# Second-layer output projection seeded with the scaled residual in PSUM, with wider score matmuls and per-tag tracking of fully written banks

A Trainium2 kernel in Tile, reviewed for correctness before it was run.

## The reference

~~~python
import math
import jax, jax.numpy as jnp
from jax import lax
import numpy as np
D_MODEL = 1024
BATCH = 1
SEQ = 256
DEPTH = 2
N_MIXERS = 2
HEAD_DIM = 64
N_MIX_HEADS = 12
W_MIX = N_MIX_HEADS * HEAD_DIM
N_MEM_HEADS = 4
W_MEM = N_MEM_HEADS * HEAD_DIM
N_MEM = 256
GMLP_CHUNK = 128
MOBA_BLOCK = 256
MOBA_TOPK = 3
MOBA_Q_BLOCK = 64
D_FF = int(math.ceil(8 * D_MODEL / 3 / 256) * 256)
ALPHA = (2.0 * DEPTH) ** 0.25
BETA = (8.0 * DEPTH) ** -0.25
LN_EPS = 1e-5
kernel_name = "hybrid_gmlp_moba_memxattn_deepnorm"
def layer_norm(x, g, b):
    xf = x.astype(jnp.float32)
    mu = jnp.mean(xf, axis=-1, keepdims=True)
    var = jnp.mean(jnp.square(xf - mu), axis=-1, keepdims=True)
    y = (xf - mu) * lax.rsqrt(var + LN_EPS)
    return (y * g.astype(jnp.float32) + b.astype(jnp.float32)).astype(x.dtype)
def gmlp_mixer(u, v, ln_g, ln_b, w_s, b_s):
    B, S, _ = u.shape
    u = jax.nn.gelu(u)
    v = layer_norm(jax.nn.gelu(v), ln_g, ln_b)
    vc = v.reshape(B, S // GMLP_CHUNK, GMLP_CHUNK, N_MIX_HEADS, HEAD_DIM)
    causal = jnp.tril(jnp.ones((GMLP_CHUNK, GMLP_CHUNK), w_s.dtype))
    w = w_s * causal[None]
    sv = jnp.einsum('gts,bcsgd->bctgd', w, vc) + b_s.T[None, None, :, :, None]
    return u * sv.reshape(B, S, W_MIX)
def moba_attention(q, k, v):
    B, S, H, dh = q.shape
    n_blk = -(-S // MOBA_BLOCK)
    Sp = n_blk * MOBA_BLOCK
    pad = ((0, 0), (0, Sp - S), (0, 0), (0, 0))
    qh = jnp.pad(q, pad).transpose(0, 2, 1, 3)
    kb = jnp.pad(k, pad).transpose(0, 2, 1, 3).reshape(B, H, n_blk, MOBA_BLOCK, dh)
    vb = jnp.pad(v, pad).transpose(0, 2, 1, 3).reshape(B, H, n_blk, MOBA_BLOCK, dh)
    k_mean = jnp.mean(kb.astype(jnp.float32), axis=3)
    topk = min(MOBA_TOPK, n_blk)
    scale = dh ** -0.5
    b_idx = jnp.arange(B)[:, None, None, None]
    h_idx = jnp.arange(H)[None, :, None, None]
    def one_query_block(c):
        start = c * MOBA_Q_BLOCK
        qc = lax.dynamic_slice_in_dim(qh, start, MOBA_Q_BLOCK, axis=2)
        j = start // MOBA_BLOCK
        blk_s = jnp.einsum('bhqd,bhnd->bhqn', qc.astype(jnp.float32), k_mean)
        blk_s = jnp.where(jnp.arange(n_blk) < j, blk_s, -jnp.inf)
        _, sel = lax.top_k(blk_s, topk)
        valid = jnp.arange(topk) < j
        k_sel = kb[b_idx, h_idx, sel]
        v_sel = vb[b_idx, h_idx, sel]
        s_sel = jnp.einsum('bhqd,bhqnkd->bhqnk', qc, k_sel).astype(jnp.float32) * scale
        s_sel = jnp.where(valid[:, None], s_sel, -jnp.inf)
        k_own = lax.dynamic_index_in_dim(kb, j, axis=2, keepdims=False)
        v_own = lax.dynamic_index_in_dim(vb, j, axis=2, keepdims=False)
        s_own = jnp.einsum('bhqd,bhkd->bhqk', qc, k_own).astype(jnp.float32) * scale
        q_pos = start + jnp.arange(MOBA_Q_BLOCK)
        k_pos = j * MOBA_BLOCK + jnp.arange(MOBA_BLOCK)
        s_own = jnp.where(k_pos[None, :] <= q_pos[:, None], s_own, -jnp.inf)
        s_all = jnp.concatenate(
            [s_sel.reshape(B, H, MOBA_Q_BLOCK, topk * MOBA_BLOCK), s_own], axis=-1)
        p = jax.nn.softmax(s_all, axis=-1)
        p_sel = p[..., :topk * MOBA_BLOCK].reshape(B, H, MOBA_Q_BLOCK, topk, MOBA_BLOCK)
        p_own = p[..., topk * MOBA_BLOCK:]
        out = (jnp.einsum('bhqnk,bhqnkd->bhqd', p_sel.astype(v.dtype), v_sel)
               + jnp.einsum('bhqk,bhkd->bhqd', p_own.astype(v.dtype), v_own))
        return out
    outs = lax.map(one_query_block, jnp.arange(Sp // MOBA_Q_BLOCK))
    out = outs.transpose(1, 2, 0, 3, 4).reshape(B, H, Sp, dh)
    return out.transpose(0, 2, 1, 3)[:, :S]
def memory_cross_attention(q_mem, mem, w_kv):
    B, S, _ = q_mem.shape
    q = q_mem.reshape(B, S, N_MEM_HEADS, HEAD_DIM)
    kv = mem @ w_kv
    k, v = jnp.split(kv, 2, axis=-1)
    k = k.reshape(B, -1, N_MEM_HEADS, HEAD_DIM)
    v = v.reshape(B, -1, N_MEM_HEADS, HEAD_DIM)
    s = jnp.einsum('bshd,bmhd->bhsm', q, k).astype(jnp.float32) * HEAD_DIM ** -0.5
    p = jax.nn.softmax(s, axis=-1).astype(v.dtype)
    return jnp.einsum('bhsm,bmhd->bshd', p, v).reshape(B, S, W_MEM)
def swiglu(x, w_in, w_out):
    g, u = jnp.split(x @ w_in, 2, axis=-1)
    return (jax.nn.silu(g) * u) @ w_out
def setup_inputs(seed: int = 0) -> dict:
    key = jax.random.key(seed)
    ks = jax.random.split(key, 16)
    n_a = (DEPTH + 1) // 2
    n_b = DEPTH // 2
    D = D_MODEL
    nrm = jax.random.normal
    f32 = jnp.float32
    return {
        "x": nrm(ks[0], (BATCH, SEQ, D), f32),
        "mem": nrm(ks[1], (BATCH, N_MEM, D), f32),
        "a_w_in": nrm(ks[2], (n_a, D, 2 * W_MIX + W_MEM), f32) * D ** -0.5,
        "a_ln_v_g": 1.0 + 0.02 * nrm(ks[3], (n_a, W_MIX), f32),
        "a_ln_v_b": 0.02 * nrm(ks[4], (n_a, W_MIX), f32),
        "a_w_s": nrm(ks[5], (n_a, N_MIX_HEADS, GMLP_CHUNK, GMLP_CHUNK), f32) * GMLP_CHUNK ** -0.5,
        "a_b_s": 1.0 + 0.1 * nrm(ks[6], (n_a, N_MIX_HEADS, GMLP_CHUNK), f32),
        "b_w_in": nrm(ks[7], (n_b, D, 3 * W_MIX + W_MEM), f32) * D ** -0.5,
        "w_mem_kv": nrm(ks[8], (DEPTH, D, 2 * W_MEM), f32) * D ** -0.5,
        "w_mix_out": nrm(ks[9], (DEPTH, W_MIX + W_MEM, D), f32) * (W_MIX + W_MEM) ** -0.5 * BETA,
        "ln_mix_g": 1.0 + 0.02 * nrm(ks[10], (DEPTH, D), f32),
        "ln_mix_b": 0.02 * nrm(ks[11], (DEPTH, D), f32),
        "w_ffn_in": nrm(ks[12], (DEPTH, D, 2 * D_FF), f32) * D ** -0.5,
        "w_ffn_out": nrm(ks[13], (DEPTH, D_FF, D), f32) * D_FF ** -0.5 * BETA,
        "ln_ffn_g": 1.0 + 0.02 * nrm(ks[14], (DEPTH, D), f32),
        "ln_ffn_b": 0.02 * nrm(ks[15], (DEPTH, D), f32),
    }
def reference(x, mem, a_w_in, a_ln_v_g, a_ln_v_b, a_w_s, a_b_s, b_w_in, w_mem_kv,
              w_mix_out, ln_mix_g, ln_mix_b, w_ffn_in, w_ffn_out, ln_ffn_g, ln_ffn_b):
    B, S, _ = x.shape
    for i in range(DEPTH):
        li = i // N_MIXERS
        if i % N_MIXERS == 0:
            h = x @ a_w_in[li]
            u, v, q_mem = jnp.split(h, [W_MIX, 2 * W_MIX], axis=-1)
            mix = gmlp_mixer(u, v, a_ln_v_g[li], a_ln_v_b[li], a_w_s[li], a_b_s[li])
        else:
            h = x @ b_w_in[li]
            q, k, v, q_mem = jnp.split(h, [W_MIX, 2 * W_MIX, 3 * W_MIX], axis=-1)
            shp = (B, S, N_MIX_HEADS, HEAD_DIM)
            mix = moba_attention(q.reshape(shp), k.reshape(shp), v.reshape(shp)).reshape(B, S, W_MIX)
        mem_out = memory_cross_attention(q_mem, mem, w_mem_kv[i])
        sub = jnp.concatenate([mix, mem_out], axis=-1) @ w_mix_out[i]
        x = layer_norm(ALPHA * x + sub, ln_mix_g[i], ln_mix_b[i])
        x = layer_norm(ALPHA * x + swiglu(x, w_ffn_in[i], w_ffn_out[i]), ln_ffn_g[i], ln_ffn_b[i])
    return x
_drawn_inputs = setup_inputs
def setup_inputs(seed=0):
    import zlib
    import numpy as np
    out = dict(_drawn_inputs(seed))
    spreads = {}
    factors = {'a_ln_v_g': 99.127, 'a_ln_v_b': 97.308, 'a_b_s': 9.893, 'mem': 3.043, 'w_mem_kv': 2.908}
    for name, (base, spread) in spreads.items():
        noise = np.random.default_rng([zlib.crc32(name.encode()), seed]).standard_normal(out[name].shape)
        drawn = base * np.exp(spread * noise) if base else spread * noise
        out[name] = __import__('jax').numpy.asarray(drawn.astype(out[name].dtype))
    for name, factor in factors.items():
        out[name] = (out[name] * factor).astype(out[name].dtype)
    return out
~~~

## The kernel before

This version passed the check below.

Parts that the change does not touch are left out, as marked.

~~~python
import numpy as np
import concourse.bass as bass
import concourse.tile as tile
from concourse import mybir
from concourse.masks import make_identity
F32 = mybir.dt.float32
F32R = mybir.dt.float32r
BF16 = mybir.dt.bfloat16
AF = mybir.ActivationFunctionType
ALU = mybir.AluOpType
AX = mybir.AxisListType
PSUM = bass.MemoryType.PSUM
P = 128
D = 1024
T = 256
KT = D // P
W_MIX = 768
W_MEM = 256
HD = 64
D_FF = 2816
PIECES = ((0, 512), (512, 1024))
LAST_PIECES = ((512, 768), (0, 512), (768, 1024))
PASSES = ((0, 0), (0, 1), (1, 0))
WARM = 28
RAW_BUFS = 6
HALF_BUFS = 13
NFF = D_FF // 256
ALPHA = 4.0 ** 0.25
EPS = 1e-5
NEG = -1e30
PLANS = ((("R", 0), ("S", 1), ("S", 3), ("S", 5), ("S", 7), ("S", 9)),) * 2
PRODUCTS = ("M1", "M5", "M2", "M6", "M3", "M7", "M4")
OPERAND = {"M1": ("11", None), "M5": ("11", "12"), "M2": ("21", None), "M3": ("22", None),
           "M6": ("11", "22"), "M7": ("12", "22"), "M4": ("21", "11")}
LOADED = ("M7",)
FIRST_LOADED = {"s1_1": ("M5", "M7")}
MOVED = ("M4",)
TAGS = {"11": "gb", "21": "vbig"}
VALUE = {"M1": ("11", None), "M2": ("21", None), "M5": ("11", "12"), "M6": ("11", "22"), "M3": ("22", None),
         "M7": ("12", "22"), "M4": ("23", "11")}
VALUE_STEPS = (("t", 0, 1), ("bv", "M1", 0), ("bv", "M1", 1), ("bv", "M2", 0), ("t", 1, 0), ("bv", "M2", 1), ("t", 1, 1), ("qm1",), ("qk0", 0), ("bv", "M5", 0), ("bv", "M5", 1), ("qk0", 1), ("bv", "M3", 0), ("bv", "M3", 1), ("qk1", 0), ("bv", "M6", 0), ("bv", "M6", 1), ("qk1", 1), ("bv", "M7", 0), ("bv", "M7", 1), ("qk2", 0), ("bv", "M4", 0), ("bv", "M4", 1))
# ... lines 42 to 97 left out
OFFS = {}
# ... lines 99 to 102 left out
W_TOTAL = _o
class View:
    def __init__(self, root, ap, chain=()):
        self.root, self.ap, self.chain = root or self, ap, chain
    def __getitem__(self, k):
# ... lines 108 to 145 left out
class Buffer(View):
    def __init__(self, pool, space, tag, bufs, shape, dtype, name):
        n = 1
        for s in shape[1:]:
            n *= s
        ap = space[:P * n].rearrange("(p n) -> p n", p=P)
        if len(shape) > 2:
            names = "abcd"[:len(shape) - 1]
            ap = ap.rearrange(f"p ({' '.join(names)}) -> p {' '.join(names)}", **dict(zip(names, shape[1:])))
        super().__init__(None, ap)
        self.pool, self.tag, self.bufs, self.dims, self.dtype, self.name = pool, tag, bufs, list(shape), dtype, name
        self.psum, self.whole = pool == "ps", False
        self.tile, self.log, self.slot, self.left, self.last, self.used = None, [], None, 0, 0.0, {}
class Op:
    def __init__(self, n, engine, name, args, kw):
        self.n, self.engine, self.name, self.args, self.kw = n, engine, name, args, kw
        out = kw["out"] if "out" in kw else args[0]
        views = [v for v in [*args, *kw.values()] if isinstance(v, View)]
        self.writes = [v for v in (out, kw.get("accum_out")) if isinstance(v, View)]
        self.reads = [v for v in views if not any(v is w for w in self.writes)]
        self.before, self.after, self.opens = {}, [], []
        self.late, self.other, self.bytes = None, None, 0
        ap = (self.writes or self.reads)[0].ap
        self.rows = ap.offset // ap.ap[0][0], ap.ap[0][1]
        self.cost()
    def calls(self):
        return {o.engine: o for o in (self, self.other) if o}
    def cost(self):
        w = max([v.width() for v in self.writes + self.reads] or [1])
        e, n = self.engine, self.name
        psum = any(v.root.psum for v in self.writes + self.reads)
        if n == "dma_start":
            v = (self.writes or self.reads)[0]
            self.bytes = 4 * v.ap.ap[0][1] * v.width()
            self.hold, self.lat = (1000 if e == "gpsimd" else 450), 0
        elif e == "tensor":
            w = self.args[2].width() if n == "matmul" else P
            f32 = n == "matmul" and self.args[2].root.dtype == F32
            self.hold = max(104, (w + 32) / 2.4) if not f32 else 0.85 * w
            self.lat = (205 + 0.36 * w if n == "matmul" else 273) if not f32 else self.hold + 280
            if self.args[1].ap.ap[0][1] == HD:
                self.hold /= 2
        elif e == "vector":
            fast = n == "tensor_scalar_mul" and w > 8
            self.lat = 225 + 0.48 * w if fast else 152 + 1.042 * w
            if n == "scalar_tensor_tensor" and not psum:
                self.lat += 57
            self.hold = self.lat - 82
        elif e == "scalar":
            self.lat = 190 + 0.842 * w + (90 if "accum_out" in self.kw else 0) - (35 if psum else 0)
            self.hold = self.lat - 98 + (100 if "accum_out" in self.kw else 0)
        else:
            self.lat = self.hold = 985 if w < 8 else 300 + 1.4 * w
class Wire:
    HARD, SOFT, BOTH, LANES = ((7000, 300), (30000, 370), (1e12, 428)), 223, (155, 123), 8
    SPARE, SKEW = (1600, 2000), 2000
    def __init__(self):
        self.now, self.hard, self.soft, self.sent = 0.0, [], [], []
    def lane(self):
# ... lines 205 to 234 left out
class Plan:
    ENGINES = ("tensor", "vector", "scalar", "gpsimd", "sync")
    STAGES = ((0, 250, 300, 200), (128000, 75, 0, 100), (180000, 250, 300, 200), (228000, 250, 300, 0), (237000, 0, 300, 0), (295000, 75, 700, 100))
    def __init__(self, nc, pools, space):
        self.nc, self.pools, self.space, self.ops, self.trials = nc, pools, space, [], []
        for e in self.ENGINES:
            setattr(self, e, self.Recorder(self, e))
    class Recorder:
        def __init__(self, plan, engine):
            self.plan, self.engine = plan, engine
        def __getattr__(self, name):
            return lambda *a, **k: self.plan.add(self.engine, name, a, k)
    def buffer(self, pool, shape, dtype, tag, name, bufs=1):
        return Buffer(pool, self.space, tag, bufs, shape, dtype, name)
    def add(self, engine, name, args, kw):
        op = Op(len(self.ops), engine, name, args, kw)
        self.ops.append(op)
# ... lines 252 to 267 left out
    def copy(self, out, src):
        return self.either(("scalar", "copy", (out, src), {}), ("vector", "tensor_copy", (out, src), {}))
    def scale(self, out, src, by):
        self.either(("scalar", "activation", (out, src, AF.Identity), {"scale": by}),
                    ("vector", "tensor_scalar_mul", (out, src, by), {}))
# ... lines 273 to 318 left out
    def simulate(self, stages):
# ... lines 320 to 338 left out
        for op in self.ops:
            for b in op.roots:
                if b.tile is None:
                    t = tags.setdefault(b.tag, {"queue": [], "slots": [(None, i) for i in range(b.bufs)]})
                    if b not in t["queue"]:
                        t["queue"].append(b)
        pe = [op for op in self.ops if op.engine == "tensor"]
        ip = 0
        wire = Wire()
# ... lines 348 to 351 left out
        out = []
        def free_at(x):
            b = x[0]
            return max([b.last] + [o.sure for o in b.moves]) if b else 0.0
        def turn(op, e):
            return max([0.0] + [t + 35 for b in op.roots if b.psum for e2, t in b.used.items() if e2 != e])
        def opening(op, e):
            t0 = max([at[op.n], turn(op, e)] + [o.sure for o in op.moves])
            if op.engine == "sync":
                t0 = max(t0, wire.lane())
            for b in op.roots:
                if b.slot is not None or b.tile is not None:
                    continue
                t = tags[b.tag]
                i = t["queue"].index(b)
                need = i + 1 if len(t["slots"]) > i else 0
                if not need:
                    return None
                fit = [x for x in t["slots"] if not b.whole or x[1] in whole]
                if not fit:
                    return None
                t0 = max(t0, min(map(free_at, fit)))
            return t0
        def hope(op, memo, depth):
            if op in memo:
                return memo[op]
            t = max([at[op.n]] + [o.sure for o in op.moves if o in gone])
            if waiting[op.n]:
                for o in op.before.values():
                    if o in gone:
                        continue
                    if o.engine == "tensor":
                        s = free["tensor"] + o.due - pe[ip].due
                    elif depth == 0 or o.name == "dma_start":
                        t = 1e12
                        break
# ... lines 388 to 392 left out
        while len(out) < len(self.ops):
            while stages and ip < len(pe) and pe[ip].due >= stages[0][0]:
                _, slip, idle, margin = stages.pop(0)
            best, again = None, False
            for e in self.ENGINES:
                if e == "tensor":
                    if ip == len(pe) or waiting[pe[ip].n]:
                        continue
                    cands = [pe[ip]]
                else:
                    cands = ready[e]
                c = [(max(free[e], t), op) for op in cands for t in (opening(op, e),) if t is not None]
                if not c:
                    continue
# ... lines 407 to 412 left out
                if e in by_late:
# ... lines 414 to 417 left out
                    for o2 in u[head[e]:head[e] + 40]:
                        if o2.late >= op.late:
                            break
                        if o2 in gone or not waiting[o2.n] or t + hold <= o2.late + lost - margin:
                            continue
                        r = hope(o2, memo, 4)
# ... lines 424 to 429 left out
                    if soon:
# ... lines 431 to 434 left out
                        elif r + o2.hold + hold < op.late + lost and r - busy[e] < idle + hold - op.calls()[e].hold:
                            free[e] = r
                            again = True
                            break
                if best is None or t < best[0]:
                    best = (t, op, e)
            if again:
                continue
            t, op, e = best
            gone.add(op)
            op.call = op.calls()[e]
            if e == "scalar" and op.name == "activation" and op.args[2] not in (AF.Identity, table):
                table = op.args[2]
                t += 1283
            if e in by_late:
# ... lines 450 to 452 left out
                rows[e] = op.rows, t + op.call.lat
            if e == "tensor" and t > free[e] + 1:
                t += 95
            op.start = t
            if e == "tensor":
                ip += 1
                if ip > 1:
                    lost += t - free[e]
            else:
                for e2 in op.calls():
                    ready[e2].remove(op)
            free[e] = busy[e] = t + op.call.hold
            op.opens = [b for b in op.roots if b.slot is None and b.tile is None]
            for b in op.opens:
                q = tags[b.tag]
                q["queue"].remove(b)
                fit = [(free_at(x), x[1], x) for x in q["slots"] if not b.whole or x[1] in whole]
                if b.psum:
                    fit = [x for x in fit if x[0] <= t and x[1] not in whole] or fit
                s = min(fit, key=lambda x: x[:2])[2]
                q["slots"].remove(s)
                b.slot = s[1]
            if e == "tensor" and (op.name == "transpose" or op.kw["start"]):
                b = op.writes[0].root
                full = op.writes[0].width() == 512 and op.writes[0].ap.ap[0][1] == P
                if b.tag == "mm":
                    (whole.add if full else whole.discard)(b.slot)
            if op.name == "dma_start":
                wire.issue(op, t)
                end = 0
            else:
                op.end = end = t + op.call.lat
            out.append(op)
            for o in op.after:
                if op.name != "dma_start":
                    same = o.engine == e == "tensor"
                    at[o.n] = max(at[o.n], t + op.call.hold if same else end + self.reach(o))
                waiting[o.n] -= 1
                if not waiting[o.n] and o.engine != "tensor":
                    for e2 in o.calls():
                        ready[e2].append(o)
            for b in op.roots:
                b.left -= 1
                b.last = max(b.last, end + 35)
                b.used[e] = end
                if op.name == "dma_start":
                    b.moves.append(op)
                if not b.left and b.slot is not None:
                    tags[b.tag]["slots"].append((b, b.slot))
        return out, lost
    def emit(self):
        def real(x):
            return x.real() if isinstance(x, View) else x
        for op in self.order():
            for b in op.opens:
                b.tile = self.pools[b.pool].tile(b.dims, b.dtype, tag=f"{b.tag}_{b.slot}", name=b.name, bufs=1)
            c = op.call
            getattr(getattr(self.nc, c.engine), c.name)(*map(real, c.args), **{k: real(v) for k, v in c.kw.items()})
class Stream:
    def __init__(self, nc, tile, wflat, split, first):
        self.nc, self.tile, self.wflat, self.split = nc, tile, wflat, split
        self.units, self.keys = weight_units(), weight_halves()
# ... lines 515 to 533 left out
    def load_ahead(self):
        while self.loaded < len(self.units):
# ... lines 536 to 548 left out
            raw = self.tile("raw", [P, 2048], F32, "raw", f"raw_{name}", RAW_BUFS)
# ... lines 550 to 552 left out
    def make(self):
# ... lines 554 to 572 left out
        hl = self.tile("spl", [P, 2, 1024], F32R, "spl", "spl_" + "_".join(map(str, key)), HALF_BUFS)
# ... lines 574 to 595 left out
def build(chip, tc, ins, out):
    ET = mybir.EngineType
    with (
        tc.tile_pool(name="const", bufs=1) as const,
        tc.tile_pool(name="raw", bufs=1) as rawp,
        tc.tile_pool(name="spl", bufs=1) as splp,
        tc.tile_pool(name="act", bufs=1) as actp,
        tc.tile_pool(name="small", bufs=1) as small,
        tc.tile_pool(name="ps", bufs=1, space=PSUM) as ps,
        tc.manual_schedule(engines={ET.PE, ET.DVE, ET.Activation, ET.Pool, ET.SP}),
    ):
# ... lines 607 to 611 left out
        def acc_tile(name):
            return tile_of("ps", [P, 512], F32, "acc", name, 4)
        def mm_tile(name):
            return tile_of("ps", [P, 512], F32, "mm", name, 4)
        def raw_tile(name):
            return tile_of("raw", [P, 2048], F32, "raw", name, RAW_BUFS)
        def work_tile(name):
            return tile_of("act", [P, 512], F32, "work", name, 9)
        def sm(name, n=1):
            return tile_of("small", [P, n], F32, f"sm{n}", name, 2 if n > 2 else 8)
        def bcast_row(row, n):
            return row.rearrange("(o n) -> o n", o=1).to_broadcast([P, n])
        def flat(s):
            return s.rearrange("p a b -> p (a b)") if len(s.shape) == 3 else s
        stream = Stream(nc, tile_of, ins["w"], split, first=4)
        def mm(o, lhsT, rhs, start, stop, on=False):
            nc.tensor.matmul(o, lhsT, rhs, start=start, stop=stop, skip_group_check=on)
        va = [[acc_tile(f"va{tt}{h}") for h in range(2)] for tt in range(2)]
        xT = tile_of("act", [P, KT, 2, T], F32R, "xT", "x0T")
        xraw = raw_tile("x0raw").rearrange("p (k t) -> p k t", t=T)
        warm = chip.const_aps.tensor(1.0, [P, P], BF16)
        def const_tile(shape, dtype, name):
            b = tile_of("const", shape, dtype, name, name)
            b.tile = const.tile(shape, dtype, name=name)
            return b
        mhalf = const_tile([P, 1], F32, "mhalf")
        chip.vector.memset(mhalf.tile, -0.5)
        for k in (1, 2):
            nc.scalar.copy(xraw[:, k, :1], mhalf)
        wt = ps.tile([P, 512], F32, tag="mm_3", name="warmup")
        for i in range(WARM):
            chip.tensor.matmul(wt[:, :P], warm, warm, start=True, stop=True)
        ident = const_tile([P, P], F32, "ident")
        make_identity(chip, ident.tile)
# ... lines 646 to 648 left out
        nc.gpsimd.affine_select(
            out=diag, in_=diag, compare_op=ALU.is_ge, fill=NEG, base=0,
            pattern=[[0, 2], [-1, P]], channel_multiplier=1)
        for i in range(4):
# ... lines 653 to 676 left out
        def x_of(t):
            return lambda s, k: t[:, k, s, :]
        def ws_proj(pst, w, xs, cols=(0, 1)):
            for j in cols:
                for k in range(KT):
# ... lines 682 to 692 left out
        def sum_tile(name):
            return tile_of("act", [P, T], F32, "sum", f"sum_{name}", 3)
        def ts_pass(pst, xs, wsl, tt, first, last):
            for n, (a, b) in enumerate(PASSES):
                mm(pst, xs(a)[:, tt * P:(tt + 1) * P], wsl(b), first and n == 0, last and n == 2)
        class LayerNorm:
            def __init__(self, tt, xres, acc, nm, joined=False):
                self.tt, self.r, self.acc, self.nm, self.joined = tt, xres[tt], acc, nm, joined
                self.stats = sm(f"st{nm}{tt}", 18)
# ... lines 702 to 713 left out
            def source(self, c0, c1):
                return self.part(c0, c1) if self.joined else self.r[:, c0:c1]
            def finish(self, gb, store=False):
                r, tt = self.r, self.tt
                mv = sm(f"mv{self.nm}{tt}", 2)
# ... lines 719 to 723 left out
                for i, (c0, c1) in enumerate(LAST_PIECES if store else PIECES):
# ... lines 725 to 727 left out
                    if store and i:
                        s0, s1 = ((0, 768), LAST_PIECES[2])[i - 1]
                        nc.sync.dma_start(out[tt * P:(tt + 1) * P, s0:s1], r[:, s0:s1])
        def transpose_x(tt, xres, xT_new, nm, keep=None, hs=range(2)):
            for h in hs:
                pt = mm_tile(f"pt{nm}{tt}{h}")
# ... lines 734 to 749 left out
        class Halves:
            def __init__(self, n):
                self.h = [tile_of("act", [P, 512], F32, f"qm{i}", f"g1mix{i}") if n == "g" else work_tile(f"b1mix{i}")
                          for i in range(2)]
# ... lines 754 to 757 left out
        class Softmax:
            def __init__(self, s, parts, nm, mask=None):
                self.p, self.parts = work_tile(f"p{nm}"), parts
                self.z = sm(f"z{nm}", 2)
# ... lines 762 to 786 left out
        def mem_transposes(pr, nm, hs=range(4), psum_tile=mm_tile):
            pts = []
            for h in hs:
                t = psum_tile(f"ptm{nm}{h}")
                for q in range(2):
                    for k in range(2):
                        nc.tensor.transpose(t[:, k * 256 + q * P:k * 256 + (q + 1) * P],
                                            pr[h].p[:, q * 256 + k * P:q * 256 + (k + 1) * P], ident)
                sb = work_tile(f"pTm{nm}{h}")
                nc.copy(sb, t)
                pts.append(sb)
            return pts
        def mem_pv(pts, vm, mix, nm, pairs=range(2)):
            for pair in pairs:
                o = mm_tile(f"pvm{nm}{pair}")
                for k in range(2):
                    for j in range(2):
                        h = 2 * pair + j
                        mm(o[HD * j:HD * j + HD, :T], vm[:, k, h * HD:(h + 1) * HD], pts[h][:, k * 256:(k + 1) * 256],
                           k == 0, k == 1)
                split(mix[6 + pair][:, 0, :], mix[6 + pair][:, 1, :], o[:, :T])
        def mem_v(name, memx):
            t = mm_tile(f"p{name}").rearrange("p (t c) -> p t c", t=2)
            sb = tile_of("act", [P, 2, W_MEM], F32, "vm", f"s{name}")
            def part(tt):
                for k in range(KT):
                    ts_pass(t[:, tt, :], lambda a: memx(a, k), lambda b: stream.rows(name, k, KT)[:, b, :], tt, k == 0, k == KT - 1)
                if tt == 1:
                    nc.copy(sb, t)
                    stream.done(name)
                return sb
            return part
        def split_q(qa, t):
            nc.scalar.mul(qa[:, 0, :], t, 0.125)
            nc.vector.scalar_tensor_tensor(qa[:, 1, :], t, 0.125, qa[:, 0, :].bitcast(F32), ALU.mult, ALU.subtract)
        def split_k(ka, t):
            split(ka[:, 0, :], ka[:, 1, :], t)
        def score_mms(ss, cols, q, qc, k, kc, first, last):
            for n, (a, b) in enumerate(PASSES):
                for par in range(2):
                    own = slice(HD * par, HD * par + HD)
                    mm(ss[par][:, cols], q[own, a, qc], k[own, b, kc], first and n == 0, last and n == 2)
        def proj_t(name, xs):
            t = mm_tile(f"h{name}").rearrange("p (j t) -> p j t", j=2)
            ws_proj(t, name, xs)
            stream.done(name)
            return t
        def mem_q(name, xk):
            qa = [tile_of("act", [P, 2, T], F32R, f"qm{c}", f"q{name}{c}") for c in range(2)]
            for c in range(2):
                t = sum_tile(f"{name}{c}")
                joint(f"h{name}{c}", name, xk, c, mm_tile, t)
                split_q(qa[c], t)
            stream.done(name)
            return qa
        def mem_k(name, memx):
            ka = [tile_of("act", [P, 2, T], F32R, f"mix{6 + c}", f"k{name}{c}") for c in range(2)]
            for c in range(2):
                t = sum_tile(f"{name}{c}")
                joint(f"h{name}{c}", name, lambda k: memT[k // 2][:, k % 2], c, mm_tile, t)
                split_k(ka[c], t)
            stream.done(name)
            return ka
        def acc_mms(acc, lhs, rhs, first, last, on=False):
            for a in range(2):
                for b in range(2 - a):
                    for h in range(2):
                        mm(acc[h], lhs(a), rhs(b, h * 512, h * 512 + 512), first and a == 0 and b == 0, last and a == 1, on)
        def closing(acc, terms, ln, on=False):
            for p, (c0, c1) in enumerate(PIECES):
                for i, (lhs, rhs) in enumerate(terms):
                    for a in range(2):
                        for b in range(2 - a):
                            mm(acc[c0 // 512][:, c0 % 512:c0 % 512 + c1 - c0], lhs(a), rhs(b, c0, c1),
                               False, i == len(terms) - 1 and a == 1, on)
                ln.piece(p)
        class OutProj:
            def __init__(self, l, mix, nm):
                self.l, self.mix, self.nm = l, mix, nm
                self.acc = [[acc_tile(f"op{nm}{tt}{h}") for h in range(2)] for tt in range(2)]
            def term(self, tt, k):
                def rhs(b, c0, c1):
                    return stream.get(f"o{self.l}_{k // 2}", k % 2)[:, b, c0:c1]
                return lambda a: self.mix[k][:, a, tt * P:(tt + 1) * P], rhs
            def step(self, tt, ks, first=False):
                for i, k in enumerate(ks):
                    acc_mms(self.acc[tt], *self.term(tt, k), first and i == 0, False)
            def close(self, tt, ks, xres, gb):
                ln = LayerNorm(tt, xres, self.acc[tt], self.nm)
                closing(self.acc[tt], [self.term(tt, k) for k in ks], ln)
                if tt == 1:
                    for i in range(4):
                        stream.done(f"o{self.l}_{i}")
                ln.finish(gb)
        def operands(A, nm, tag):
            a11, a12, a21, a22 = A[0, 0], A[0, 1], A[1, 0], A[1, 1]
            nc.vector.tensor_sub(a22, a22, a21)
            nc.vector.tensor_sub(a21, a11, a21)
            nc.vector.scalar_tensor_tensor(a11, a11, -1.0, a22, ALU.mult, ALU.subtract)
            nc.vector.scalar_tensor_tensor(a12, a12, -1.0, a11, ALU.mult, ALU.subtract)
            left = {}
            for i, (m, a) in enumerate((("M5", a22), ("M3", a12), ("M6", a11), ("M7", a21))):
                hl = [tag(2 * i + j, f"S{nm}{m}{j}").rearrange("p a t -> p (a t)") for j in range(2)]
                split(hl[0], hl[1], a)
                left[m] = lambda a, k, hl=hl: hl[a][:, k * P:(k + 1) * P]
            return left
        class Ffn:
            def __init__(self, l, xs, xres, nm):
                self.l, self.xs, self.xres, self.nm = l, xs, xres, nm
                self.hts, self.acc, self.left, self.ps, self.h, self.pending, self.turn = {}, None, {}, {}, {}, [], []
                for m, tt, h in (("M1", 0, 0), ("M2", 0, 1), ("M4", 1, 1)):
                    self.left[m] = lambda a, k, tt=tt, h=h: self.xs(a, 4 * h + k)[:, tt * P:(tt + 1) * P]
            def alloc(self):
                self.acc = [[acc_tile(f"fo{self.nm}{tt}{h}") for h in range(2)] for tt in range(2)]
                for tt in range(2):
                    for h, (c0, c1) in enumerate(PIECES):
                        nc.scalar.activation(self.acc[tt][h], self.xres[tt][:, c0:c1], AF.Identity, scale=ALPHA)
            def ht_tile(self, c):
                if c not in self.hts:
                    mates = [c, c + 1] if c else [c]
                    t = tile_of("spl", [P, 2, 1024], F32R, "spl", f"ht{self.nm}{c}", HALF_BUFS)
                    for j, m in enumerate(mates):
                        self.hts[m] = t[:, j, :].rearrange("p (s k t) -> p s k t", s=2, k=2)
                return self.hts[c]
            def sums(self, A):
                tags = [f"mix{k}" for k in range(6)] + ["qm0", "qm1"]
                self.left.update(operands(A, self.nm, lambda i, name: tile_of("act", [P, 2, T], F32R, tags[i], name)))
            def chunk_in(self, c, i, tts):
                u, x = f"r{self.l}_{c}_{'AB'[i // 2]}", i % 2
                w = stream.get(u, x)
                if self.l == 0:
                    self.turned_in(c, i, w)
# ... lines 919 to 1027 left out
            def run(self, mid=None):
# ... lines 1029 to 1046 left out
                return self.gb
            def term(self, c, k, tt):
                def rhs(b, c0, c1):
                    return stream.get(f"w{self.l}_{c}", k)[:, b, c0:c1]
# ... lines 1051 to 1202 left out
        A = {}
# ... lines 1204 to 1215 left out
        A = {}
        ffn.end_tile(1, lambda: transpose_x(0, xres, x2T, "b", A, (0,))).finish(gb)
        xs = x_of(x2T)
        vt = raw_tile("vt").rearrange("p (a c) -> p a c", a=2)
        mix = [tile_of("act", [P, 2, T], F32R, f"mix{k}", f"mix1_{k}") for k in range(6)]
        qks, prs, pTs = {}, {}, {}
        def qk_half(hp, j, tile=None):
            if hp < 5:
                t = sum_tile(f"qk{hp}{j}")
                joint(f"qk{hp}{j}", f"qk{hp}", lambda k: x2T[:, k], j, tile or mm_tile, t)
            else:
                t = (tile or mm_tile)(f"qk{hp}{j}")[:, :T]
                c = W_MIX + j * P
                for tt in range(2):
                    nc.tensor.transpose(t[:, tt * P:(tt + 1) * P], vt[:, tt, c:c + P], ident)
            if j == 0:
                if hp % 2 == 0:
                    both = tile_of("spl", [P, 2, 1024], F32R, "spl", f"qks{hp}", HALF_BUFS)
                    for n in range(2):
                        qks[hp + n] = both[:, n, :].rearrange("p (a s t) -> p a s t", a=2, s=2)
                split_q(qks[hp][:, 0], t)
            else:
                if hp < 5:
                    stream.done(f"qk{hp}")
                split_k(qks[hp][:, 1], t)
        def scores(hp, tile=acc_tile):
            q, k = qks[hp][:, 0], qks[hp][:, 1]
            ss = [tile(f"s{hp}{par}") for par in range(2)]
            score_mms(ss, slice(0, 128), q, slice(0, 128), k, slice(0, 128), True, False)
            score_mms(ss, slice(128, 384), q, slice(128, 256), k, slice(0, 256), False, True)
            return [Softmax(s, [(0, 128), (128, 384)], f"b{hp}{j}", mask) for j, s in enumerate(ss)]
        def att_t(hp):
            pts = []
            for j in range(2):
                t = mm_tile(f"pt{hp}{j}")
                for c in range(3):
                    nc.tensor.transpose(t[:, c * P:(c + 1) * P], prs[hp][j].p[:, c * P:(c + 1) * P], ident)
                sb = work_tile(f"pT{hp}{j}")
                nc.copy(sb[:, :384], t[:, :384])
                pts.append(sb)
            return pts
        def att_pv(hp):
            o = mm_tile(f"pv{hp}")
            for j in range(2):
                h = 2 * hp + j
                rows = slice(j * HD, (j + 1) * HD)
                mm(o[rows, 0:256], vt[:, 0, h * HD:(h + 1) * HD], pTs[hp][j][:, 0:256], True, False)
                mm(o[rows, 128:256], vt[:, 1, h * HD:(h + 1) * HD], pTs[hp][j][:, 256:384], False, True)
            split(mix[hp][:, 0, :], mix[hp][:, 1, :], o[:, :256])
        pts, pr_mem = [], []
        def all_scores(hps, hs=(), tile=None):
            new = []
            if hs:
                new = mem_scores(qm, km1, "m1", (mm_tile, mm_tile), hs)
                pr_mem.extend(new)
            for hp in hps:
                prs[hp] = scores(hp, tile or (mm_tile if hp == 5 else acc_tile))
            for p in new + [p for hp in hps for p in prs[hp]]:
                p.normalise()
        def products(pair):
            att_pv(2 * pair)
            att_pv(2 * pair + 1)
            mix.append(tile_of("act", [P, 2, T], F32R, f"mix{6 + pair}", f"mix1_{6 + pair}"))
            mem_pv(pts, vm1, mix, "1", (pair,))
        def left_of(tt, h):
# ... lines 1281 to 1284 left out
        def bv_product(m, x):
            X, Y, Z = (banks[n] for n in "XYZ")
# ... lines 1287 to 1300 left out
            elif m == "M5":
                nc.copy(value[1][1], Z)
            elif m == "M3":
                nc.copy(value[0][1], Z)
            elif m == "M6":
                nc.vector.scalar_tensor_tensor(value[0][1], value[0][1], -1.0, X, ALU.mult, ALU.subtract)
            elif m == "M7":
                nc.vector.scalar_tensor_tensor(value[1][1], value[1][1], -1.0, X, ALU.mult, ALU.subtract)
            elif m == "M4":
                nc.copy(value[1][0], X)
        for st in VALUE_STEPS:
            if st[0] == "bv":
                bv_product(*st[1:])
            elif st[0] == "t":
                transpose_x(st[1], xres, x2T, "b", A, st[2:])
                if st[1:] == (1, 1):
                    left.update(operands(A, "v", lambda i, name: tile_of("act", [P, 2, T], F32R, f"mix{i}", name) if i < 6 else
                                         tile_of("act", [P, 2, T], F32R, "work", name, 9)))
            elif st[0] == "qm1":
                qm = mem_q("qm1", lambda k: x2T[:, k])
            else:
                qk_half(int(st[0][2]), st[1])
        all_scores((0, 1), (0, 1))
        qk_half(2, 1)
        qk_half(3, 0)
        pTs[0] = att_t(0)
        qk_half(3, 1, acc_tile)
        pTs[1] = att_t(1)
        pts += mem_transposes(pr_mem, "1", (0, 1), acc_tile)
        qk_half(4, 0)
        products(0)
        all_scores((2, 3), (2, 3))
        qk_half(4, 1)
        qk_half(5, 0)
        qk_half(5, 1)
        op = OutProj(1, mix, "c")
        op.step(0, [0, 1], first=True)
        pTs[2] = att_t(2)
        op.step(0, [6])
        pTs[3] = att_t(3)
        pts += mem_transposes(pr_mem, "1", (2, 3), acc_tile)
        gb = [Halves(n) for n in "gb"]
        products(1)
        all_scores((4, 5))
        op.step(0, [2, 3, 7])
        pTs[4] = att_t(4)
        op.step(1, [6], first=True)
        pTs[5] = att_t(5)
        op.step(1, [0])
        att_pv(4)
        att_pv(5)
        op.step(1, [7])
        op.close(0, [4, 5], xres, gb)
        op.step(1, [1, 2, 3])
        x3T = tile_of("act", [P, KT, 2, T], F32R, "xT", "x3T")
        A = {}
        transpose_x(0, xres, x3T, "c", A)
        op.close(1, [4, 5], xres, gb)
        ffn = Ffn(1, x_of(x3T), xres, "g")
        stream.held.clear()
        def second_tile():
            transpose_x(1, xres, x3T, "c", A)
            ffn.sums(A)
        gb = ffn.run(second_tile)
        ffn.end_tile(0, lambda: ffn.turn_tile(NFF - 2, 1)).finish(gb, store=True)
        ffn.last_tile(1, gb)
        nc.emit()
# ... lines 1368 to 1418 left out
def kernel(**inputs):
# ... lines 1420 to 1426 left out
    for n, a in arrays.items():
        feed[f"in_{n}"] = a
        aps[n] = nc.dram_tensor(f"in_{n}", a.shape, mybir.dt.from_np(a.dtype), kind="ExternalInput").ap()
    out = nc.dram_tensor("out_0", (T, D), F32, kind="ExternalOutput").ap()
# ... lines 1431 to 1435 left out
~~~

## The change

The layer-1 output projection should start from ALPHA times the residual already in its accumulators, as the FFN accumulators do, so that the layer norm reads PSUM directly and the separate residual add goes away. That needs banks whose written-bits are all set. The score matmuls of head pairs 2 and 4 are therefore widened to cover the rest of their banks, and the planner tracks fully written banks by tag and slot. The four projection accumulators are marked so that they open only in such banks.

~~~diff
--- before.py
+++ after.py
@@ -163,9 +163,9 @@
         views = [v for v in [*args, *kw.values()] if isinstance(v, View)]
         self.writes = [v for v in (out, kw.get("accum_out")) if isinstance(v, View)]
         self.reads = [v for v in views if not any(v is w for w in self.writes)]
         self.before, self.after, self.opens = {}, [], []
-        self.late, self.other, self.bytes = None, None, 0
+        self.late, self.other, self.bytes, self.fills = None, None, 0, False
         ap = (self.writes or self.reads)[0].ap
         self.rows = ap.offset // ap.ap[0][0], ap.ap[0][1]
         self.cost()
     def calls(self):
@@ -366,9 +366,9 @@
                 i = t["queue"].index(b)
                 need = i + 1 if len(t["slots"]) > i else 0
                 if not need:
                     return None
-                fit = [x for x in t["slots"] if not b.whole or x[1] in whole]
+                fit = [x for x in t["slots"] if not b.whole or (b.tag, x[1]) in whole]
                 if not fit:
                     return None
                 t0 = max(t0, min(map(free_at, fit)))
             return t0
@@ -465,19 +465,21 @@
             op.opens = [b for b in op.roots if b.slot is None and b.tile is None]
             for b in op.opens:
                 q = tags[b.tag]
                 q["queue"].remove(b)
-                fit = [(free_at(x), x[1], x) for x in q["slots"] if not b.whole or x[1] in whole]
+                fit = [(free_at(x), x[1], x) for x in q["slots"] if not b.whole or (b.tag, x[1]) in whole]
                 if b.psum:
-                    fit = [x for x in fit if x[0] <= t and x[1] not in whole] or fit
+                    fit = [x for x in fit if x[0] <= t and (b.tag, x[1]) not in whole] or fit
                 s = min(fit, key=lambda x: x[:2])[2]
                 q["slots"].remove(s)
                 b.slot = s[1]
             if e == "tensor" and (op.name == "transpose" or op.kw["start"]):
                 b = op.writes[0].root
                 full = op.writes[0].width() == 512 and op.writes[0].ap.ap[0][1] == P
-                if b.tag == "mm":
-                    (whole.add if full else whole.discard)(b.slot)
+                (whole.add if full else whole.discard)((b.tag, b.slot))
+            elif op.fills:
+                b = op.writes[0].root
+                whole.add((b.tag, b.slot))
             if op.name == "dma_start":
                 wire.issue(op, t)
                 end = 0
             else:
@@ -624,9 +626,9 @@
         def flat(s):
             return s.rearrange("p a b -> p (a b)") if len(s.shape) == 3 else s
         stream = Stream(nc, tile_of, ins["w"], split, first=4)
         def mm(o, lhsT, rhs, start, stop, on=False):
-            nc.tensor.matmul(o, lhsT, rhs, start=start, stop=stop, skip_group_check=on)
+            return nc.tensor.matmul(o, lhsT, rhs, start=start, stop=stop, skip_group_check=on)
         va = [[acc_tile(f"va{tt}{h}") for h in range(2)] for tt in range(2)]
         xT = tile_of("act", [P, KT, 2, T], F32R, "xT", "x0T")
         xraw = raw_tile("x0raw").rearrange("p (k t) -> p k t", t=T)
         warm = chip.const_aps.tensor(1.0, [P, P], BF16)
@@ -820,12 +822,17 @@
             nc.scalar.mul(qa[:, 0, :], t, 0.125)
             nc.vector.scalar_tensor_tensor(qa[:, 1, :], t, 0.125, qa[:, 0, :].bitcast(F32), ALU.mult, ALU.subtract)
         def split_k(ka, t):
             split(ka[:, 0, :], ka[:, 1, :], t)
-        def score_mms(ss, cols, q, qc, k, kc, first, last):
+        def score_mms(ss, cols, q, qc, k, kc, first, last, fill=False):
             for n, (a, b) in enumerate(PASSES):
                 for par in range(2):
                     own = slice(HD * par, HD * par + HD)
+                    if fill and n == 0:
+                        to = slice(cols.start, 512)
+                        op = mm(ss[par][:, to], q[own, a, qc], k.rearrange("p s t -> p (s t)")[own, :512 - cols.start], first, False)
+                        op.fills = True
+                        continue
                     mm(ss[par][:, cols], q[own, a, qc], k[own, b, kc], first and n == 0, last and n == 2)
         def proj_t(name, xs):
             t = mm_tile(f"h{name}").rearrange("p (j t) -> p j t", j=2)
             ws_proj(t, name, xs)
@@ -859,22 +866,31 @@
                         for b in range(2 - a):
                             mm(acc[c0 // 512][:, c0 % 512:c0 % 512 + c1 - c0], lhs(a), rhs(b, c0, c1),
                                False, i == len(terms) - 1 and a == 1, on)
                 ln.piece(p)
+        def seed(acc, xres):
+            for h, (c0, c1) in enumerate(PIECES):
+                nc.scalar.activation(acc[h], xres[:, c0:c1], AF.Identity, scale=ALPHA)
         class OutProj:
-            def __init__(self, l, mix, nm):
-                self.l, self.mix, self.nm = l, mix, nm
+            def __init__(self, l, mix, nm, xres=None):
+                self.l, self.mix, self.nm, self.joined = l, mix, nm, xres is not None
                 self.acc = [[acc_tile(f"op{nm}{tt}{h}") for h in range(2)] for tt in range(2)]
+                self.xres = xres
+                for pair in self.acc if self.joined else ():
+                    for b in pair:
+                        b.whole = True
             def term(self, tt, k):
                 def rhs(b, c0, c1):
                     return stream.get(f"o{self.l}_{k // 2}", k % 2)[:, b, c0:c1]
                 return lambda a: self.mix[k][:, a, tt * P:(tt + 1) * P], rhs
             def step(self, tt, ks, first=False):
+                if first and self.joined:
+                    seed(self.acc[tt], self.xres[tt])
                 for i, k in enumerate(ks):
-                    acc_mms(self.acc[tt], *self.term(tt, k), first and i == 0, False)
+                    acc_mms(self.acc[tt], *self.term(tt, k), first and i == 0 and not self.joined, False, self.joined)
             def close(self, tt, ks, xres, gb):
-                ln = LayerNorm(tt, xres, self.acc[tt], self.nm)
-                closing(self.acc[tt], [self.term(tt, k) for k in ks], ln)
+                ln = LayerNorm(tt, xres, self.acc[tt], self.nm, self.joined)
+                closing(self.acc[tt], [self.term(tt, k) for k in ks], ln, self.joined)
                 if tt == 1:
                     for i in range(4):
                         stream.done(f"o{self.l}_{i}")
                 ln.finish(gb)
@@ -898,10 +914,9 @@
                     self.left[m] = lambda a, k, tt=tt, h=h: self.xs(a, 4 * h + k)[:, tt * P:(tt + 1) * P]
             def alloc(self):
                 self.acc = [[acc_tile(f"fo{self.nm}{tt}{h}") for h in range(2)] for tt in range(2)]
                 for tt in range(2):
-                    for h, (c0, c1) in enumerate(PIECES):
-                        nc.scalar.activation(self.acc[tt][h], self.xres[tt][:, c0:c1], AF.Identity, scale=ALPHA)
+                    seed(self.acc[tt], self.xres[tt])
             def ht_tile(self, c):
                 if c not in self.hts:
                     mates = [c, c + 1] if c else [c]
                     t = tile_of("spl", [P, 2, 1024], F32R, "spl", f"ht{self.nm}{c}", HALF_BUFS)
@@ -1241,9 +1256,9 @@
         def scores(hp, tile=acc_tile):
             q, k = qks[hp][:, 0], qks[hp][:, 1]
             ss = [tile(f"s{hp}{par}") for par in range(2)]
             score_mms(ss, slice(0, 128), q, slice(0, 128), k, slice(0, 128), True, False)
-            score_mms(ss, slice(128, 384), q, slice(128, 256), k, slice(0, 256), False, True)
+            score_mms(ss, slice(128, 384), q, slice(128, 256), k, slice(0, 256), False, True, hp in (2, 4))
             return [Softmax(s, [(0, 128), (128, 384)], f"b{hp}{j}", mask) for j, s in enumerate(ss)]
         def att_t(hp):
             pts = []
             for j in range(2):
@@ -1332,9 +1347,9 @@
         all_scores((2, 3), (2, 3))
         qk_half(4, 1)
         qk_half(5, 0)
         qk_half(5, 1)
-        op = OutProj(1, mix, "c")
+        op = OutProj(1, mix, "c", xres)
         op.step(0, [0, 1], first=True)
         pTs[2] = att_t(2)
         op.step(0, [6])
         pTs[3] = att_t(3)
~~~

## The check

The check is the build for the chip, then a run in the instruction-level simulator with its race detector on. The run must end, and the outputs must be finite and agree with the reference within bounds. The ways it can end:

A. it passes
B. a data race: two accesses to the same memory (SBUF, PSUM or DRAM) that nothing orders, a PSUM bank conflict among them
C. a semaphore race: a wait that different increments can meet, or an increment or clear that is not ordered with a wait and can change what the wait sees
D. deadlock or hang: instructions wait on each other for ever, whether the build finds the cycle, the simulator stops, or the run times out
E. NaN or inf turns up in an output or on the way
F. wrong values: finite, but they differ from the reference by more than the check allows
G. a read of memory that was never written or still holds another tile's data, or an access out of bounds
H. the build refuses the kernel: no space, an operand or instruction that the hardware rules do not allow, or a check of the builder such as low-precision accumulation
I. the chip stops the program with an error

## The review, before the run

**Written-bits under the seeded accumulators (highest risk).** Every `opc` matmul now runs with start False, because `step` passes `first and i == 0 and not self.joined`. Each of the 512 columns in all four quadrants must therefore have its bit set before the seed lands. By the Trainium skill's PSUM page, a ScalarE write changes no bits, and a matmul without start overwrites where the bit is clear.

- For hp 2 and 4, the first `score_mms` starts columns 0:128, which clears the bank and sets those bits.
- The fill pass then writes 128:512 with start False. The bits there are clear, so it overwrites and sets them.
- M is 128, so all quadrants are covered and the whole bank is set.
- Later passes never start, so `whole.add` is truthful.

**Values in the fill pass.** `k.rearrange("p s t -> p (s t)")[own, :384]` is 256 columns of k high followed by 128 of k low.
- Columns 128:384 receive q_hi·k_hi, exactly the pass `(0, 0)` that it replaces.
- Columns 384:512 receive finite values. The softmax parts `(0, 128), (128, 384)` do not cover them, and the seed later overwrites all 512.
- `split_k` writes both halves of k, so nothing unwritten is read. The extra read of k low is an ordinary dependency on the view.

**Slot supply, acc tag, four slots.** The queue is s20, s21, s30, s31, opc00, opc01, ptm12, ptm13, s40, s41, opc10, opc11.
- PE order is fixed. `products(0)` needs the ptm10 and ptm11 copies, and `att_t(1)` needs the earlier softmaxes. scores(3) needs the qk31 sum. The four score tiles therefore take four different slots, and s30 has no need of s20's.
- opc00 and opc01 find two whole slots once the softmaxes of pair 2 have read them.
- ptm12 comes later on PE than the first `opc0` matmuls, so it cannot steal a whole slot. It uses the s30 and s31 slots.
- s40 and s41 then take those two slots and make them whole. opc10 and opc11 follow.
- At index 4, opc10 cannot jump ahead, because `len(t["slots"]) > i` fails. No circular wait appears.

**Tracking.** The visible lookups and updates all use `(b.tag, slot)`. A narrow start or any transpose discards. A 512-wide, 128-row start adds. A slot returns to the list only after its occupant's last op, so its state is final when it is tested.

**FFN accumulators after this.** The `fo` tiles are not marked whole. They reuse the four `opc` slots, two whole from pair 2 and two from pair 4, with no start in between. The preference for non-whole slots finds none and falls back. In layer 0 the unseeded projection still starts 512 wide.

**Seed ordering.** The seed reads `xres` before `finish` overwrites it. The matmul follows the seed as a write after a write. The seed covers the full tile, so accumulation never reads another tile's bytes. This is the pattern `Ffn.alloc` already used, with the same `skip_group_check`.

**Layer norm.** `joined=True` makes `source` return the PSUM part. The accumulator already holds ALPHA·x + sub, so the residual is not added twice. tt 0 gets terms 0,1,6,2,3,7,4,5 and tt 1 gets 6,0,7,1,2,3,4,5, so all eight are present.

**Group check on scores.** The group still starts at 0:128 and stops on 128:384. The old code also left 0:128 without its own stop, so an unstopped 384:512 is nothing new.

**Races and bank conflicts.** The two `par` matmuls write different banks. Tile orders slot reuse across PE, ScalarE and VectorE. The 384-column float32r operand fits one bank.

**Least trusted place.** `op.fills = True` relies on `Plan.add` returning the op, and the end of `add` is not shown. `copy` returns the result of `either`, which suggests that it does. The initial value of `whole` is also hidden; an empty set is what fits the rest.

Chances: A 0.80, B 0.02, C 0.01, D 0.05, E 0.01, F 0.05, G 0.02, H 0.04, I 0.00.

Forecast: A

## The result

The version passed the check.

## An earlier try

An earlier version of this change gave wrong values:

~~~text
output 0 (1, 256, 1024): relative error 3.167e-01 (under 2e-2 is asked for); farthest at (0, 147, 950): -0.3384133279323578 for 2.6430630683898926
~~~

From that version to this one:

~~~diff
--- before.py
+++ after.py
@@ -158,19 +158,19 @@
         self.tile, self.log, self.slot, self.left, self.last, self.used = None, [], None, 0, 0.0, {}
 class Op:
     def __init__(self, n, engine, name, args, kw):
         self.n, self.engine, self.name, self.args, self.kw = n, engine, name, args, kw
         out = kw["out"] if "out" in kw else args[0]
         views = [v for v in [*args, *kw.values()] if isinstance(v, View)]
         self.writes = [v for v in (out, kw.get("accum_out")) if isinstance(v, View)]
         self.reads = [v for v in views if not any(v is w for w in self.writes)]
         self.before, self.after, self.opens = {}, [], []
-        self.late, self.other, self.bytes = None, None, 0
+        self.late, self.other, self.bytes, self.fills = None, None, 0, False
         ap = (self.writes or self.reads)[0].ap
         self.rows = ap.offset // ap.ap[0][0], ap.ap[0][1]
         self.cost()
     def calls(self):
         return {o.engine: o for o in (self, self.other) if o}
     def cost(self):
         w = max([v.width() for v in self.writes + self.reads] or [1])
         e, n = self.engine, self.name
         psum = any(v.root.psum for v in self.writes + self.reads)
@@ -361,19 +361,19 @@
                 t0 = max(t0, wire.lane())
             for b in op.roots:
                 if b.slot is not None or b.tile is not None:
                     continue
                 t = tags[b.tag]
                 i = t["queue"].index(b)
                 need = i + 1 if len(t["slots"]) > i else 0
                 if not need:
                     return None
-                fit = [x for x in t["slots"] if not b.whole or x[1] in whole]
+                fit = [x for x in t["slots"] if not b.whole or (b.tag, x[1]) in whole]
                 if not fit:
                     return None
                 t0 = max(t0, min(map(free_at, fit)))
             return t0
         def hope(op, memo, depth):
             if op in memo:
                 return memo[op]
             t = max([at[op.n]] + [o.sure for o in op.moves if o in gone])
             if waiting[op.n]:
@@ -460,29 +460,31 @@
                     lost += t - free[e]
             else:
                 for e2 in op.calls():
                     ready[e2].remove(op)
             free[e] = busy[e] = t + op.call.hold
             op.opens = [b for b in op.roots if b.slot is None and b.tile is None]
             for b in op.opens:
                 q = tags[b.tag]
                 q["queue"].remove(b)
-                fit = [(free_at(x), x[1], x) for x in q["slots"] if not b.whole or x[1] in whole]
+                fit = [(free_at(x), x[1], x) for x in q["slots"] if not b.whole or (b.tag, x[1]) in whole]
                 if b.psum:
-                    fit = [x for x in fit if x[0] <= t and x[1] not in whole] or fit
+                    fit = [x for x in fit if x[0] <= t and (b.tag, x[1]) not in whole] or fit
                 s = min(fit, key=lambda x: x[:2])[2]
                 q["slots"].remove(s)
                 b.slot = s[1]
             if e == "tensor" and (op.name == "transpose" or op.kw["start"]):
                 b = op.writes[0].root
                 full = op.writes[0].width() == 512 and op.writes[0].ap.ap[0][1] == P
-                if b.tag == "mm":
-                    (whole.add if full else whole.discard)(b.slot)
+                (whole.add if full else whole.discard)((b.tag, b.slot))
+            elif op.fills:
+                b = op.writes[0].root
+                whole.add((b.tag, b.slot))
             if op.name == "dma_start":
                 wire.issue(op, t)
                 end = 0
             else:
                 op.end = end = t + op.call.lat
             out.append(op)
             for o in op.after:
                 if op.name != "dma_start":
                     same = o.engine == e == "tensor"
@@ -619,19 +621,19 @@
             return tile_of("act", [P, 512], F32, "work", name, 9)
         def sm(name, n=1):
             return tile_of("small", [P, n], F32, f"sm{n}", name, 2 if n > 2 else 8)
         def bcast_row(row, n):
             return row.rearrange("(o n) -> o n", o=1).to_broadcast([P, n])
         def flat(s):
             return s.rearrange("p a b -> p (a b)") if len(s.shape) == 3 else s
         stream = Stream(nc, tile_of, ins["w"], split, first=4)
         def mm(o, lhsT, rhs, start, stop, on=False):
-            nc.tensor.matmul(o, lhsT, rhs, start=start, stop=stop, skip_group_check=on)
+            return nc.tensor.matmul(o, lhsT, rhs, start=start, stop=stop, skip_group_check=on)
         va = [[acc_tile(f"va{tt}{h}") for h in range(2)] for tt in range(2)]
         xT = tile_of("act", [P, KT, 2, T], F32R, "xT", "x0T")
         xraw = raw_tile("x0raw").rearrange("p (k t) -> p k t", t=T)
         warm = chip.const_aps.tensor(1.0, [P, P], BF16)
         def const_tile(shape, dtype, name):
             b = tile_of("const", shape, dtype, name, name)
             b.tile = const.tile(shape, dtype, name=name)
             return b
         mhalf = const_tile([P, 1], F32, "mhalf")
@@ -815,22 +817,27 @@
                     nc.copy(sb, t)
                     stream.done(name)
                 return sb
             return part
         def split_q(qa, t):
             nc.scalar.mul(qa[:, 0, :], t, 0.125)
             nc.vector.scalar_tensor_tensor(qa[:, 1, :], t, 0.125, qa[:, 0, :].bitcast(F32), ALU.mult, ALU.subtract)
         def split_k(ka, t):
             split(ka[:, 0, :], ka[:, 1, :], t)
-        def score_mms(ss, cols, q, qc, k, kc, first, last):
+        def score_mms(ss, cols, q, qc, k, kc, first, last, fill=False):
             for n, (a, b) in enumerate(PASSES):
                 for par in range(2):
                     own = slice(HD * par, HD * par + HD)
+                    if fill and n == 0:
+                        to = slice(cols.start, 512)
+                        op = mm(ss[par][:, to], q[own, a, qc], k.rearrange("p s t -> p (s t)")[own, :512 - cols.start], first, False)
+                        op.fills = True
+                        continue
                     mm(ss[par][:, cols], q[own, a, qc], k[own, b, kc], first and n == 0, last and n == 2)
         def proj_t(name, xs):
             t = mm_tile(f"h{name}").rearrange("p (j t) -> p j t", j=2)
             ws_proj(t, name, xs)
             stream.done(name)
             return t
         def mem_q(name, xk):
             qa = [tile_of("act", [P, 2, T], F32R, f"qm{c}", f"q{name}{c}") for c in range(2)]
             for c in range(2):
@@ -862,18 +869,21 @@
                 ln.piece(p)
         def seed(acc, xres):
             for h, (c0, c1) in enumerate(PIECES):
                 nc.scalar.activation(acc[h], xres[:, c0:c1], AF.Identity, scale=ALPHA)
         class OutProj:
             def __init__(self, l, mix, nm, xres=None):
                 self.l, self.mix, self.nm, self.joined = l, mix, nm, xres is not None
                 self.acc = [[acc_tile(f"op{nm}{tt}{h}") for h in range(2)] for tt in range(2)]
                 self.xres = xres
+                for pair in self.acc if self.joined else ():
+                    for b in pair:
+                        b.whole = True
             def term(self, tt, k):
                 def rhs(b, c0, c1):
                     return stream.get(f"o{self.l}_{k // 2}", k % 2)[:, b, c0:c1]
                 return lambda a: self.mix[k][:, a, tt * P:(tt + 1) * P], rhs
             def step(self, tt, ks, first=False):
                 if first and self.joined:
                     seed(self.acc[tt], self.xres[tt])
                 for i, k in enumerate(ks):
                     acc_mms(self.acc[tt], *self.term(tt, k), first and i == 0 and not self.joined, False, self.joined)
@@ -1241,19 +1251,19 @@
                 split_q(qks[hp][:, 0], t)
             else:
                 if hp < 5:
                     stream.done(f"qk{hp}")
                 split_k(qks[hp][:, 1], t)
         def scores(hp, tile=acc_tile):
             q, k = qks[hp][:, 0], qks[hp][:, 1]
             ss = [tile(f"s{hp}{par}") for par in range(2)]
             score_mms(ss, slice(0, 128), q, slice(0, 128), k, slice(0, 128), True, False)
-            score_mms(ss, slice(128, 384), q, slice(128, 256), k, slice(0, 256), False, True)
+            score_mms(ss, slice(128, 384), q, slice(128, 256), k, slice(0, 256), False, True, hp in (2, 4))
             return [Softmax(s, [(0, 128), (128, 384)], f"b{hp}{j}", mask) for j, s in enumerate(ss)]
         def att_t(hp):
             pts = []
             for j in range(2):
                 t = mm_tile(f"pt{hp}{j}")
                 for c in range(3):
                     nc.tensor.transpose(t[:, c * P:(c + 1) * P], prs[hp][j].p[:, c * P:(c + 1) * P], ident)
                 sb = work_tile(f"pT{hp}{j}")
                 nc.copy(sb[:, :384], t[:, :384])
~~~

## Why

**What had to hold.** With `self.joined` true, every projection matmul runs with start False. Per the Trainium skill's PSUM page, such a matmul adds only where the written-bit is set. A ScalarE write, such as `seed`, leaves the bits alone. Each bank under an `opc` accumulator therefore needs all 512 columns marked before the seed arrives.

**The earlier try decides this.** It already had `seed`, `joined` and the start-free matmuls. It lacked the fill matmul, `b.whole = True` and the tagged tracking, and it gave relative error 3.167e-01.
- Its score tiles wrote columns 0:384 only. The start on 0:128 cleared the bank's bits, so 384:512 stayed clear.
- A projection matmul on such a bank overwrites the seed in those columns, and ALPHA times the residual is lost there.
- The farthest error, row 147 and column 950, falls in token tile 1 and the second piece. Its bank column is 950 − 512 = 438, inside 384:512.
- One point agrees with the account but does not give the extent of the damage. A bank last used by `mem_transposes` could also have been partly unmarked.

**How the fill completes a bank.** In `score_mms` the fill pass writes `slice(cols.start, 512)`, which is 128:512, with `first` False. Those bits are clear after the 0:128 start, so it overwrites and sets them in all 128 partitions. Had this pass carried start True, it would have cleared the bits of 0:128 (not run).

**Why the wider operand is harmless.** The flattened k gives 256 columns of the high half, then 128 of the low half. Columns 128:384 receive the product they had before. Columns 384:512 receive finite values that the softmax parts `(0, 128), (128, 384)` skip and the seed replaces.

**How the accumulators reach those banks.** `b.whole = True` restricts them to slots where `(b.tag, x[1]) in whole`.
- `products(0)` and `att_t(1)` come before the pair 2 scores on the tensor engine. With `att_t(0)`, they use the copies and softmaxes that drain the earlier `acc` tiles shown, except `qk31`, so three slots are back by then. The pair 3 scores need the `qk31` sum, which frees the fourth.
- Pairs 2 and 3 take four different slots, helped by the preference `(b.tag, x[1]) not in whole`.
- `opc00` and `opc01` open before the later `mem_transposes` on the tensor engine and take the two pair 2 banks.
- `ptm12` and `ptm13` get the pair 3 banks, then `s40` and `s41` reuse them and mark them. `opc10` and `opc11` follow.

If no whole bank ever came free, `opening` would keep returning None and the plan could not be finished (not run).

**Tag in the key.** The old set held bare slot numbers, updated for `mm` only. With that key an `acc` buffer marked whole would have been judged by an `mm` bank of the same number (not run).

**Order.** Emission fixes each tile by `tag=f"{b.tag}_{b.slot}"` with one buffer. Tile orders successive users of a bank, and the seed precedes its matmuls as a write to the same tile. The bank history planned at build is therefore the one executed.

**No double residual.** `LayerNorm` receives `self.joined`, so `source` reads the accumulator part instead of the residual row.

**Not settled.** The earlier try lacked fill, whole marking and tagged keys together, so no run separates them. The actual slot numbers are not printed. The second fill, for head pair 4, was not tested apart from the first.

## On a chip

The skill's PSUM page reports the rule used here as measured on trn2: engine writes leave the written-bits alone, and a matmul without start sets the columns it writes. The pass leaves open whether the seeded sums come out the same on silicon; no chip run is shown. Whether the planner's timing estimates match the chip rests on nothing shown, though they should affect speed rather than order, since Tile's waits order the accesses.

## The review in hindsight

The forecast was right. The deciding step was asking that "Each of the 512 columns in all four quadrants must therefore have its bit set before the seed lands" and then showing that the fill pass overwrites and marks 128:512 without a start. The earlier try confirms that this was the right question: without the fill and the whole marking, the values were wrong, and the farthest error lies in bank column 438.

The slot trace then closed the second doubt by following the tensor engine's fixed order from `products(0)` through `opc11`. The review named its open points, the return value of `Plan.add` and the initial `whole` set, and the pass is consistent with both being as it supposed.

One thin spot remains. It said that "s30 has no need of s20's" from the slot count, and left out at that step the planner's preference for banks not in `whole`, which also steers later tiles away from the marked ones while an unmarked one is free. The conclusion stands.

## What to carry to other kernels

When an accumulator is seeded by ScalarE or VectorE with anything but 0 and its matmuls carry no start, check that every column and quadrant that it covers already has its written-bit set by earlier matmuls. Trace the bank's last start or transpose and everything written after it: a narrow start clears the whole bank's bits in the quadrants it writes, and columns that neither it nor a later matmul writes lose the seed. Check also that slot assignment ties the seeded tile to such a bank, with bookkeeping keyed by pool tag as well as slot number. When values are wrong, reduce the bad column modulo the bank width and compare it with the range that the bank's previous user left unwritten.
